# A change to a kernel

A Trainium2 kernel in Tile. Each change is traced through the code before it is run; then its result is given, and at the end why.

## The inputs

From the reference program:

~~~python
D_MODEL = 1024
BATCH = 1
SEQ = 512
DEPTH = 1
PLE_DIM = 256
D_POOL = 512
POOL_WINDOWS = (2, 4, 8, 16)
N_POOL_GROUPS = len(POOL_WINDOWS)
POOL_GROUP = D_POOL // N_POOL_GROUPS
D_ATTN = D_MODEL - D_POOL
N_HEADS = 8
HEAD_DIM = D_ATTN // N_HEADS
MOBA_BLOCK = 256
MOBA_TOPK = 3
Q_CHUNK = 32
NUM_BUCKETS = 32
MAX_DISTANCE = 128
D_FF = 2816
CONV_WIDTH = 3
EPS = 1e-6
D_IN = D_POOL + 3 * D_ATTN
kernel_name = "hybrid_pool_moba_convffn_block"
_drawn_inputs = setup_inputs
def setup_inputs(seed: int = 0) -> dict:
    key = jax.random.key(seed)
    ks = jax.random.split(key, 20)
    f32 = jnp.float32
    nrm = lambda k, shape, s: jax.random.normal(k, shape, f32) * s
    gain = lambda k: 1.0 + nrm(k, (DEPTH, D_MODEL), 0.05)
    return {
        "x": nrm(ks[0], (BATCH, SEQ, D_MODEL), 1.0),
        "p": nrm(ks[1], (DEPTH, BATCH, SEQ, PLE_DIM), 1.0),
        "rel_bias": nrm(ks[2], (NUM_BUCKETS, N_HEADS), 0.5),
        "g_mix_pre": gain(ks[3]),
        "g_mix_post": gain(ks[4]),
        "g_ffn_pre": gain(ks[5]),
        "g_ffn_post": gain(ks[6]),
        "w_in": nrm(ks[7], (DEPTH, D_MODEL, D_IN), D_MODEL ** -0.5),
        "w_pool": nrm(ks[8], (DEPTH, N_POOL_GROUPS, POOL_GROUP, POOL_GROUP), POOL_GROUP ** -0.5),
        "pool_scale": 1.0 + nrm(ks[9], (DEPTH, D_POOL), 0.1),
        "w_out": nrm(ks[10], (DEPTH, D_MODEL, D_MODEL), D_MODEL ** -0.5),
        "w_up": nrm(ks[11], (DEPTH, D_MODEL, 2 * D_FF), D_MODEL ** -0.5),
        "conv_w": nrm(ks[12], (DEPTH, CONV_WIDTH, D_FF), CONV_WIDTH ** -0.5),
        "conv_b": nrm(ks[13], (DEPTH, D_FF), 0.02),
        "w_down": nrm(ks[14], (DEPTH, D_FF, D_MODEL), D_FF ** -0.5),
        "w_ple": nrm(ks[15], (DEPTH, PLE_DIM, D_MODEL), PLE_DIM ** -0.5),
        "w_ple_gate": nrm(ks[16], (DEPTH, D_MODEL, D_MODEL), D_MODEL ** -0.5),
    }
def setup_inputs(seed=0):
    import zlib
    import numpy as np
    out = dict(_drawn_inputs(seed))
    spreads = {}
    factors = {'conv_b': 5.198}
    for name, (base, spread) in spreads.items():
        noise = np.random.default_rng([zlib.crc32(name.encode()), seed]).standard_normal(out[name].shape)
        drawn = base * np.exp(spread * noise) if base else spread * noise
        out[name] = __import__('jax').numpy.asarray(drawn.astype(out[name].dtype))
    for name, factor in factors.items():
        out[name] = (out[name] * factor).astype(out[name].dtype)
    return out
~~~

## The kernel

This version passes the check below.

~~~python
import math
from contextlib import ExitStack
import numpy as np
import concourse.bass as bass
import concourse.tile as tile
from concourse import mybir
from concourse._compat import with_exitstack
from concourse.masks import make_identity
F32 = mybir.dt.float32
F32R = mybir.dt.float32r
AF = mybir.ActivationFunctionType
ALU = mybir.AluOpType
PSUM = bass.MemoryType.PSUM
DRAM = bass.MemoryType.DRAM
P = 128
S = 512
D = 1024
NT = S // P
KD = D // P
PLE = 256
H = 8
DH = 64
FF = 2816
NF = FF // P
EPS = 1e-6
VW = 640
MASKED = 3.0e38
GELU_C = math.sqrt(2.0 / math.pi)
GELU_A = 0.044715
class _Weights:
    RAW, PAIRS = 2, 6
    def __init__(self, nc, pool):
        self.nc, self.pool = nc, pool
        self.chunks, self.raw, self.pairs = [], {}, {}
        self.loaded = self.split = self.used = 0
    def cols(self, w, col):
        self.chunks.append((w[:, col:col + 256].rearrange("(k p) c -> p k c", p=P), 2))
    def rows(self, w, k0, n, col, width):
        src = w[k0 * P:(k0 + n) * P, col:col + width]
        self.chunks.append((src.rearrange("(k p) c -> p k c", p=P), 1))
    def load(self, between=None):
        c = self.loaded
        src, _ = self.chunks[c]
        raw = self.pool.tile([P, 2048], F32, tag="raw", name=f"raw{c}", bufs=self.RAW)
        self.raw[c] = raw.rearrange("p (a b) -> p a b", a=src.shape[1])
        n = 2 if c < 2 else 1
        step = src.shape[1] // n
        for i in range(n):
            part = slice(i * step, (i + 1) * step)
            self.nc.sync.dma_start(self.raw[c][:, part, :], src[:, part, :])
            if between is not None:
                between(i)
        self.loaded += 1
    def ahead(self, n):
        while self.split < min(self.used + n, 2 * len(self.chunks)):
            c, s = divmod(self.split, 2)
            while self.loaded <= c:
                self.load()
            raw, axis = self.raw[c], self.chunks[c][1]
            half = raw.shape[axis] // 2
            part = slice(s * half, (s + 1) * half)
            view = raw[:, part, :] if axis == 1 else raw[:, :, part]
            pair = []
            for kind in "hl":
                t = self.pool.tile([P, 1024], F32R, tag="w" + kind, name=f"w{kind}{self.split}", bufs=self.PAIRS)
                pair.append(t.rearrange("p (a b) -> p a b", a=view.shape[1]))
            self.nc.scalar.copy(pair[0], view)
            self.nc.vector.tensor_sub(pair[1], view, pair[0].bitcast(F32))
            self.pairs[self.split] = pair
            self.split += 1
            if s == 1:
                del self.raw[c]
                while self.loaded < min(c + 1 + self.RAW, len(self.chunks)):
                    self.load()
    def take(self):
        self.ahead(1)
        self.used += 1
        return self.pairs.pop(self.used - 1)
@with_exitstack
def hybrid_layer(ctx, tc, x, p, rel_bias, g_mix_pre, g_mix_post, g_ffn_pre, g_ffn_post, w_in, w_pool,
                 pool_scale, w_out, w_up, conv_w, conv_b, w_down, w_ple, w_ple_gate, onehot, out):
    nc = tc.nc
    act, dve, pool, pe, sp = nc.scalar, nc.vector, nc.gpsimd, nc.tensor, nc.sync
    const = ctx.enter_context(tc.tile_pool(name="const", bufs=1))
    small = ctx.enter_context(tc.tile_pool(name="small", bufs=6))
    keep = ctx.enter_context(tc.tile_pool(name="keep", bufs=1))
    wts = ctx.enter_context(tc.tile_pool(name="wts", bufs=1))
    psum = ctx.enter_context(tc.tile_pool(name="psum", bufs=1, space=PSUM))
    dram = ctx.enter_context(tc.tile_pool(name="dram", bufs=1, space=DRAM))
    banks = {"mm": 2, "s": 3, "pt": 3}
    def bank(name, tag="mm"):
        return psum.tile([P, 512], F32, tag=tag, name=name, bufs=banks[tag])
    W = _Weights(nc, wts)
    for k0 in (0, 4):
        W.rows(w_in, k0, 4, 1536, 512)
    W.cols(w_in, 512)
    W.cols(w_in, 1024)
    W.cols(w_in, 0)
    W.cols(w_in, 768)
    W.cols(w_in, 1280)
    W.cols(w_in, 256)
    for n in range(2):
        for k0 in (0, 4):
            W.rows(w_out, k0, 4, 512 * n, 512)
    for fb in range(NF // 2):
        W.cols(w_up, 256 * fb)
        W.cols(w_up, FF + 256 * fb)
        if fb == 0:
            W.rows(w_ple, 0, 2, 0, D)
    for _ in range(2):
        for fb in range(NF // 2):
            W.rows(w_down, 2 * fb, 2, 0, D)
    for n in range(2):
        for k0 in (0, 4):
            W.rows(w_ple_gate, k0, 4, 512 * n, 512)
    def mm3(o, st, mv, first, last):
        pe.matmul(o, st[1], mv[0], start=first, stop=False)
        pe.matmul(o, st[0], mv[1], start=False, stop=False)
        pe.matmul(o, st[0], mv[0], start=False, stop=last)
    def split(pair, src):
        act.copy(pair[0], src)
        dve.tensor_sub(pair[1], src, pair[0].bitcast(F32))
    ident = const.tile([P, P], F32, name="ident")
    make_identity(nc, ident)
    mhalf = const.tile([P, 1], F32, name="mhalf")
    pool.memset(mhalf, -0.5)
    def gains(pl, g, name):
        t = pl.tile([P, D], F32, name=name)
        sp.dma_start(t, bass.AP(tensor=g.tensor, offset=g.offset, ap=[[0, P], [1, D]]))
        return t
    def mean_square(src, junk, name):
        ms = small.tile([P, 1], F32, tag="ms", name=name)
        act.activation(junk, src, AF.Square, scale=D ** -0.5, accum_out=ms)
        return ms
    def rstd_of(ms, name, add=EPS):
        r = small.tile([P, 1], F32, tag="rstd", name=name)
        pool.tensor_scalar(r, ms, add, None, op0=ALU.add)
        pool.tensor_tensor(out=r, in0=r, in1=mhalf, op=ALU.pow)
        return r
    hT = [keep.tile([P, NT, KD, P], F32R, name=f"hT{i}") for i in range(2)]
    def put_transposed(t, src, tag):
        for c in range(2):
            ps = bank(f"tr{t}_{c}", tag)
            for k in range(4):
                pe.transpose(ps[:, k * P:(k + 1) * P], src[:, (4 * c + k) * P:(4 * c + k + 1) * P], ident)
            split([q[:, t, 4 * c:4 * c + 4] for q in hT], ps.rearrange("p (k q) -> p k q", k=4))
    def h_moving(k, half=None):
        part = slice(0, NT) if half is None else slice(2 * half, 2 * half + 2)
        return [q[:, part, k, :] for q in hT]
    def h_stationary(t, k):
        return [q[:, t, k, :] for q in hT]
    def token_product(o, t, subs, ks, first, last, st):
        for k in ks:
            mm3(o, st(t, k), [q[:, k % 2, :] for q in subs[k // 2]], first and k == ks[0], last and k == ks[-1])
    ph1 = ExitStack()
    yt_pool = ph1.enter_context(tc.tile_pool(name="yt", bufs=1, side="right"))
    yT = [yt_pool.tile([P, KD, S], F32R, name=f"yT{i}") for i in range(2)]
    at = ExitStack()
    ap_ = at.enter_context(tc.tile_pool(name="attn", bufs=1, reuse_waits="tile"))
    V = ap_.tile([P, NT, H // 2, 2, 2, DH], F32R, name="V")
    T = ap_.tile([P, H, S], F32, name="T")
    early_ctx = ExitStack()
    early = early_ctx.enter_context(tc.tile_pool(name="early", bufs=1))
    ones = early.tile([1, P], F32, name="ones")
    pool.memset(ones, 1.0)
    g_row = early.tile([1, D], F32, name="g_row")
    xs = [early.tile([P, D], F32, name=f"xa{t}") for t in range(NT)]
    def load_x(t):
        sp.dma_start(xs[t], x[t * P:(t + 1) * P, :])
    sp.dma_start(g_row, bass.AP(tensor=g_mix_pre.tensor, offset=g_mix_pre.offset, ap=[[0, 1], [1, D]]))
    load_x(0)
    W.load(lambda i: load_x(1) if i == 1 else None)
    W.load(lambda i: load_x(2) if i == 1 else None)
    load_x(3)
    oh = early.tile([32, VW], F32, name="oh")
    sp.dma_start(oh, onehot)
    rb = early.tile([32, H], F32, name="rb")
    sp.dma_start(rb, rel_bias)
    g_ps = [bank(f"g_pre{c}", "s") for c in range(2)]
    for c in range(2):
        pe.matmul(g_ps[c], ones, g_row[:, c * 512:(c + 1) * 512], start=True, stop=True)
    hn = {}
    def first_norm(t):
        hn[t] = early.tile([P, D], F32, tag="hn", name=f"hn{t}", bufs=2)
        r = rstd_of(mean_square(xs[t], hn[t], f"msx{t}"), f"rx{t}")
        for c in range(2):
            part = slice(c * 512, (c + 1) * 512)
            dve.scalar_tensor_tensor(hn[t][:, part], xs[t][:, part], r, g_ps[c], op0=ALU.mult, op1=ALU.mult)
    vps = {}
    def keep_values(t):
        v = vps[t].rearrange("p (g e d) -> p g e d", e=2, d=DH)
        for e in range(2):
            split((V[:, t, :, e, e, :], V[:, t, :, e, 1 - e, :]), v[:, :, e, :])
    def value_part(t, ks, first, last):
        if first:
            vps[t] = bank(f"v{t}")
        token_product(vps[t], t, vsub, ks, first, last, h_stationary)
    vsub = []
    first_norm(0)
    W.ahead(1)
    put_transposed(0, hn[0], "pt")
    W.ahead(2)
    first_norm(1)
    vsub += [W.take() for _ in range(2)]
    value_part(0, range(4), True, False)
    vsub += [W.take() for _ in range(2)]
    put_transposed(1, hn[1], "pt")
    value_part(0, range(4, KD), False, True)
    first_norm(2)
    keep_values(0)
    put_transposed(2, hn[2], "pt")
    value_part(1, range(KD), True, True)
    first_norm(3)
    put_transposed(3, hn[3], "pt")
    W.ahead(2)
    keep_values(1)
    value_part(2, range(KD), True, True)
    keep_values(2)
    value_part(3, range(KD), True, True)
    keep_values(3)
    vb = early.tile([H, VW], F32, name="vb")
    for c in range(2):
        ps = bank(f"vb{c}", "s")
        pe.matmul(ps[:H, :VW // 2], rb, oh[:, c * VW // 2:(c + 1) * VW // 2], start=True, stop=True)
        act.mul(vb[:, c * VW // 2:(c + 1) * VW // 2], ps[:H, :VW // 2], -1.0)
    dve.memset(vb[:, S:], MASKED)
    scr = dram.tile([H, P, VW], F32, name="scr")
    sp.dma_start(scr, vb[:, None, :].to_broadcast([H, P, VW]))
    sp.dma_start(T, bass.AP(tensor=scr.tensor, offset=scr.offset + 127, ap=[[VW - 1, P], [P * VW, H], [1, S]]))
    early_ctx.close()
    ap2 = at.enter_context(tc.tile_pool(name="attn2", bufs=1, reuse_waits="tile"))
    wpool = ap2.tile([P, S], F32, tag="d", name="wpool", bufs=1).rearrange("p (g d) -> p g d", g=4)
    sp.dma_start(wpool, w_pool.rearrange("g c d -> c g d"))
    wp = [ap2.tile([P, 4, P], F32R, name=f"wp{i}") for i in range(2)]
    pscale = ap2.tile([P, 4], F32, name="pscale")
    with nc.allow_non_contiguous_dma(reason="512 values"):
        sp.dma_start(pscale, pool_scale.rearrange("(g p) -> p g", p=P))
    inv_count = ap2.tile([P, 16], F32, name="inv_count")
    pool.iota(inv_count, pattern=[[1, 16]], base=1, channel_multiplier=0, allow_small_or_imprecise_dtypes=True)
    dve.reciprocal(inv_count, inv_count)
    ub = [ap2.tile([P, 16 + S], F32, name=f"u{i}") for i in range(3)]
    for u in ub:
        pool.memset(u[:, :16], 0.0)
    def project(name, tag="mm"):
        w = W.take()
        ps = bank(name, tag)
        for k in range(KD):
            mm3(ps, [q[:, k, :] for q in w], h_moving(k), k == 0, k == KD - 1)
        W.ahead(3)
        return ps
    qT, kT, L = {}, {}, {}
    def query(hp):
        ps = project(f"q{hp}")
        qT[hp] = ap2.tile([P, S], F32, tag="qT", name=f"qT{hp}", bufs=2)
        act.mul(qT[hp], ps, -(DH ** -0.5))
    def key(hp):
        ps = project(f"k{hp}")
        kT[hp] = ap2.tile([P, S], F32, tag="kT", name=f"kT{hp}", bufs=2)
        act.copy(kT[hp], ps)
    place = {3: (0, 0, 768), 2: (1, 0, 384), 0: (1, 384, 0), 1: (2, 0, 128)}
    def scores(h):
        hp, e = divmod(h, 2)
        rows = slice(e * DH, (e + 1) * DH)
        bk = [bank(f"s{h}_{b}", "s") for b in range(3)]
        for i, (b, c, _) in place.items():
            n = (i + 1) * P
            pe.matmul(bk[b][:, c:c + n], qT[hp][rows, i * P:n], kT[hp][rows, :n], start=True, stop=True)
        L[h] = ap2.tile([P, 1280], F32, tag="L", name=f"L{h}", bufs=1)
        m = small.tile([P, 12], F32, tag="m", name=f"m{h}", bufs=2)
        for i, (b, c, o) in place.items():
            n = (i + 1) * P
            l = L[h][:, o:o + n]
            dve.tensor_tensor_reduce(out=l, in0=bk[b][:, c:c + n], in1=T[:, h, S - n:], scale=1.0, scalar=MASKED,
                                     op0=ALU.add, op1=ALU.min, accum_out=m[:, i:i + 1])
            act.activation(l, l, AF.Exp, bias=m[:, i:i + 1], scale=-1.0, accum_out=m[:, 4 + i:5 + i])
        dve.reciprocal(m[:, 8:], m[:, 4:8])
        for i, (b, c, o) in place.items():
            l = L[h][:, o:o + (i + 1) * P]
            dve.tensor_scalar_mul(l, l, m[:, 8 + i:9 + i])
    PT = [ap2.tile([P, 1408], F32R, name=f"PT{i}") for i in range(2)]
    pool.memset(ub[0], 0.0)
    for q in PT:
        act.copy(q[:, :P], ub[0][:, :P])
    groups = (((0, 0), (0, 1), (0, 2), (0, 3)), ((1, 1), (1, 2), (1, 3)), ((2, 2), (2, 3), (3, 3)))
    def transposes(h):
        at_ = P
        for b, blocks in enumerate(groups):
            ps = bank(f"pt{h}_{b}", "pt")
            for c, (j, i) in enumerate(blocks):
                o = place[i][2] + j * P
                pe.transpose(ps[:, c * P:(c + 1) * P], L[h][:, o:o + P], ident)
            n = len(blocks) * P
            split([q[:, at_:at_ + n] for q in PT], ps[:, :n])
            at_ += n
    def moving(q, j):
        if j < 3:
            o = (P, P + 512, P + 896)[j]
            return q[:, o:o + (NT - j) * P]
        return q.rearrange("p (a b) -> p a b", b=P)[:, 0::10, :]
    def values(h):
        hp, e = divmod(h, 2)
        ps = bank(f"o{h}", "pt")
        for j in range(NT):
            o = ps[:, min(j, 2) * P:]
            if j == 3:
                o = o.rearrange("p (a b) -> p a b", b=P)
            w = V[:, j, hp, e].rearrange("p a d -> p (a d)")
            for c in (1, 0):
                pe.matmul(o, w, moving(PT[c], j), start=j == 0 and c == 1, stop=j == NT - 1 and c == 0)
        rows = slice(e * DH, (e + 1) * DH)
        other = slice((1 - e) * DH, (2 - e) * DH)
        hi, lo = (q[rows, 4 + hp, :] for q in yT)
        t = ap2.tile([P, S], F32, tag="t", name=f"t{h}", bufs=1)
        act.copy(t[rows, :], ps[other, :])
        act.copy(hi, ps[rows, :])
        d = ap2.tile([P, S], F32, tag="d", name=f"d{h}", bufs=1)
        dve.tensor_sub(d[rows, :], ps[rows, :], hi.bitcast(F32))
        dve.tensor_add(lo, d[rows, :], t[rows, :])
    pooled = {}
    def pool_in(g):
        w = 2 << g
        ps = project(f"u{g}")
        act.copy(ub[0][:, 16:], ps)
        src = ub[0]
        for lvl in range(g + 1):
            nxt = ub[1 + lvl % 2]
            pool.tensor_tensor(out=nxt[:, 16:], in0=src[:, 16:], in1=src[:, 16 - (1 << lvl):16 + S - (1 << lvl)],
                               op=ALU.add)
            src = nxt
        pool.tensor_tensor(out=src[:, 16:16 + w], in0=src[:, 16:16 + w], in1=inv_count[:, :w], op=ALU.mult)
        pool.tensor_scalar(src[:, 16 + w:], src[:, 16 + w:], 1.0 / w, None, op0=ALU.mult)
        pooled[g] = ap2.tile([P, S], F32, tag="pd", name=f"pd{g}", bufs=2)
        pool.tensor_tensor(out=pooled[g], in0=src[:, 16:], in1=ub[0][:, 16:], op=ALU.subtract)
    def pool_mid(g):
        src = pooled[g]
        pooled[g] = [ap2.tile([P, S], F32R, tag=f"p{i}", name=f"p{i}_{g}", bufs=1) for i in range(2)]
        split(pooled[g], src)
    def pool_out(g, tag="mm"):
        mp = bank(f"mix{g}", tag)
        mm3(mp, [q[:, g, :] for q in wp], pooled[g], True, True)
        act.mul(yT[0][:, g, :], mp, pscale[:, g:g + 1])
        dve.scalar_tensor_tensor(yT[1][:, g, :], mp, pscale[:, g:g + 1], yT[0][:, g, :].bitcast(F32),
                                 op0=ALU.mult, op1=ALU.subtract)
    def y_stationary(t, k):
        return [q[:, k, t * P:(t + 1) * P] for q in yT]
    yb = {}
    part = (4, 5, 0, 1, 6)
    query(0)
    query(1)
    key(0)
    key(1)
    split(wp, wpool)
    scores(0)
    fills = {0: [lambda: pool_in(0)], 1: [lambda: pool_in(1)],
             2: [lambda: query(2), lambda: pool_out(0)],
             3: [lambda: query(3), lambda: key(2), lambda: pool_out(1)],
             4: [lambda: key(3)], 5: [lambda: pool_in(2)],
             6: [lambda: pool_in(3)]}
    after = {1: lambda: pool_mid(0), 2: lambda: pool_mid(1), 6: lambda: pool_mid(2)}
    for h in range(H - 1):
        for f in fills[h]:
            f()
        transposes(h)
        scores(h + 1)
        values(h)
        if h in after:
            after[h]()
    wo = []
    def out_part(t, n, ks, first, last):
        if first:
            yb[t, n] = bank(f"y{t}_{n}", "mm" if t < 2 else "s")
        token_product(yb[t, n], t, wo, ks, first, last, y_stationary)
    wo = [W.take() for _ in range(4)]
    out_part(0, 0, part, True, False)
    transposes(H - 1)
    pool_out(2, "pt")
    out_part(1, 0, part, True, False)
    values(H - 1)
    pool_mid(3)
    out_part(2, 0, part, True, False)
    pool_out(3, "pt")
    out_part(3, 0, part, True, False)
    at.close()
    res = ctx.enter_context(tc.tile_pool(name="res", bufs=1, reuse_waits="tile"))
    X = [res.tile([P, D], F32, name=f"x{t}") for t in range(NT)]
    E = res.tile([P, NT, D], F32, name="ple")
    op_ = ph1.enter_context(tc.tile_pool(name="outp", bufs=1, side="right", reuse_waits="tile"))
    g_post = gains(op_, g_mix_post, "g_mix_post")
    g_pre = gains(op_, g_ffn_pre, "g_ffn_pre")
    for t in range(NT):
        sp.dma_start(X[t], x[t * P:(t + 1) * P, :])
    pin = res.tile([P, NT, PLE], F32, name="pin")
    sp.dma_start(pin, p.rearrange("(t q) c -> q t c", q=P))
    cw = res.tile([P, 4, NF], F32, name="cw")
    with nc.allow_non_contiguous_dma(reason="11k values, once"):
        sp.dma_start(cw[:, :3, :], conv_w.rearrange("w (f p) -> p w f", p=P))
        sp.dma_start(cw[:, 3, :], conv_b.rearrange("(f p) -> p f", p=P))
    ya = [op_.tile([P, D], F32, tag="ya", name=f"ya{t}", bufs=4) for t in range(NT)]
    s0 = []
    for t in range(NT):
        out_part(t, 0, (2, 3, 7), False, True)
        if t == NT - 1:
            wo = [W.take() for _ in range(4)]
            W.ahead(1)
        junk = op_.tile([P, D], F32, tag="hn", name=f"junk{t}", bufs=2)
        ms = mean_square(yb[t, 0], junk[:, :512], f"msy{t}_0")
        s = op_.tile([P, 1], F32, tag="s0", name=f"s0_{t}", bufs=NT)
        pool.tensor_scalar(s, ms, EPS, None, op0=ALU.add)
        s0.append(s)
        dve.tensor_mul(ya[t][:, :512], yb[t, 0], g_post[:, :512])
        if t < NT - 1:
            W.ahead(2)
    def second_norm(t, n=0):
        hn = op_.tile([P, D], F32, tag="hn", name=f"h2n{t}", bufs=2)
        ms = mean_square(yb[t, 1], hn[:, :512], f"msy{t}_1")
        dve.tensor_mul(ya[t][:, 512:], yb[t, 1], g_post[:, 512:])
        r = rstd_of(ms, f"ry{t}", s0[t])
        dve.scalar_tensor_tensor(X[t], ya[t], r, X[t], op0=ALU.mult, op1=ALU.add)
        ms = mean_square(X[t], hn, f"msh{t}")
        dve.tensor_mul(ya[t], X[t], g_pre)
        r = rstd_of(ms, f"rh{t}")
        W.ahead(n)
        dve.tensor_scalar_mul(hn, ya[t], r)
        return hn
    hn = [None] * NT
    low, high = range(4), range(4, KD)
    out_part(0, 1, range(KD), True, True)
    W.ahead(2)
    hn[0] = second_norm(0)
    out_part(1, 1, range(KD), True, True)
    hn[1] = second_norm(1)
    out_part(2, 1, low, True, False)
    put_transposed(0, hn[0], "pt")
    out_part(2, 1, high, False, True)
    hn[2] = second_norm(2)
    out_part(3, 1, low, True, False)
    put_transposed(1, hn[1], "pt")
    out_part(3, 1, high, False, True)
    W.ahead(3)
    hn[3] = second_norm(3, 4)
    c_ = {}
    def gate_post(f, pg):
        c0 = cp.tile([P, S], F32, tag="c0", name=f"c0_{f}")
        act.activation(c0, pg, AF.Identity, bias=cw[:, 3, f:f + 1], scale=cw[:, 2, f:f + 1])
        dve.scalar_tensor_tensor(c0[:, 1:], pg[:, :S - 1], cw[:, 1, f:f + 1], c0[:, 1:], op0=ALU.mult, op1=ALU.add)
        dve.scalar_tensor_tensor(c0[:, 2:], pg[:, :S - 2], cw[:, 0, f:f + 1], c0[:, 2:], op0=ALU.mult, op1=ALU.add)
        sq = cp.tile([P, S], F32, tag="sq", name=f"sq_{f}")
        act.square(sq, c0)
        dve.tensor_scalar(sq, sq, GELU_A * GELU_C, GELU_C, op0=ALU.mult, op1=ALU.add)
        dve.tensor_mul(sq, sq, c0)
        act.activation(sq, sq, AF.Tanh)
        dve.scalar_tensor_tensor(c0, sq, 1.0, c0, op0=ALU.add, op1=ALU.mult)
        c_[f] = c0
    def value_post(f, pv):
        dve.scalar_tensor_tensor(M[:, f, :], c_.pop(f), 0.5, pv, op0=ALU.mult, op1=ALU.mult)
    first = []
    def up_half(i, half):
        w, ps = first[i]
        for k in range(KD):
            mm3(ps[:, half * 256:(half + 1) * 256], [q[:, k, :] for q in w], h_moving(k, half), k == 0, k == KD - 1)
    for i in range(4):
        first.append((W.take(), bank(f"up{i}", "mm" if i < 2 else "s")))
        if i == 1:
            put_transposed(2, hn[2], "pt")
        if i == 3:
            put_transposed(3, hn[3], "pt")
            W.ahead(2)
        up_half(i, 0)
    ph1.close()
    late = ExitStack()
    lp = late.enter_context(tc.tile_pool(name="late", bufs=1, reuse_waits="tile"))
    M = lp.tile([P, NF, S], F32, name="M")
    dn_ctx = ExitStack()
    dp = dn_ctx.enter_context(tc.tile_pool(name="down", bufs=2, side="right", reuse_waits="tile"))
    g_post = gains(dp, g_ffn_post, "g_ffn_post")
    m_ = {}
    def m_split(i):
        if i < 2 * NF and i not in m_:
            pair, f = divmod(i, NF)
            m_[i] = [dp.tile([P, 2 * P], F32R, tag=f"m{c}", name=f"m{c}_{i}", bufs=3) for c in "hl"]
            split(m_[i], M[:, f, 2 * pair * P:2 * (pair + 1) * P])
    cp_ctx = ExitStack()
    cp = cp_ctx.enter_context(tc.tile_pool(name="conv", bufs=2, side="right", reuse_waits="tile"))
    for i, (post, f) in enumerate(((gate_post, 0), (gate_post, 1), (value_post, 0), (value_post, 1))):
        up_half(i, 1)
        W.ahead(min(3 + i, 5))
        post(f, first[i][1])
    pT = [cp.tile([P, 2, S], F32R, name=f"pT{i}", bufs=1) for i in range(2)]
    we = [W.take() for _ in range(2)]
    for k in range(2):
        ps = bank(f"trp{k}", "pt")
        for t in range(NT):
            pe.transpose(ps[:, t * P:(t + 1) * P], pin[:, t, k * P:(k + 1) * P], ident)
        split([q[:, k, :] for q in pT], ps)
    def embedding(t, n):
        ps = bank(f"e{t}_{n}", "pt")
        for k in range(2):
            mm3(ps, [q[:, k, t * P:(t + 1) * P] for q in pT], [q[:, 0, n * 512:(n + 1) * 512] for q in we[k]],
                k == 0, k == 1)
        act.copy(E[:, t, n * 512:(n + 1) * 512], ps)
    tags = ("mm", "s", "mm", "s", "s")
    u = 0
    for fb in range(1, NF // 2):
        for post in (gate_post, value_post):
            for f in (2 * fb, 2 * fb + 1):
                post(f, project(f"{post.__name__[:4]}{f}", tags[u % 5]))
                if f == NF - 1 and post is gate_post:
                    for c in range(3):
                        m_split(c)
                if u < 4:
                    embedding(u, 0)
                    embedding(u, 1)
                u += 1
    cp_ctx.close()
    zp = dn_ctx.enter_context(tc.tile_pool(name="down2", bufs=2, side="right", reuse_waits="tile"))
    def third_norm(t, acc):
        z = zp.tile([P, D], F32, tag="z", name=f"z{t}")
        ms = [mean_square(acc[n], z[:, n * 512:(n + 1) * 512], f"msd{t}_{n}") for n in range(2)]
        yield
        s = small.tile([P, 1], F32, tag="s1", name=f"s1_{t}")
        pool.tensor_scalar(s, ms[0], EPS, None, op0=ALU.add)
        r = rstd_of(ms[1], f"rd{t}", s)
        for n in range(2):
            dve.tensor_mul(z[:, n * 512:(n + 1) * 512], acc[n], g_post[:, n * 512:(n + 1) * 512])
            yield
        dve.scalar_tensor_tensor(X[t], z, r, X[t], op0=ALU.mult, op1=ALU.add)
        yield
        put_transposed(t, X[t], "mm" if t < 2 else "s")
        yield
    def steps(gens):
        for g in gens:
            yield from g
    todo = iter(())
    for pair in range(2):
        t0 = 2 * pair
        tg = ("mm", "mm", "s", "s") if pair == 0 else ("s", "pt", "pt", "pt")
        acc = [[bank(f"d{t0 + a}_{n}", tg[2 * a + n]) for n in range(2)] for a in range(2)]
        for f in range(NF):
            i = pair * NF + f
            for c in range(3):
                m_split(i + c)
            w = W.take()
            m = m_.pop(i)
            m_[i] = None
            for a in range(2):
                for n in range(2):
                    mm3(acc[a][n], [q[:, a * P:(a + 1) * P] for q in m], [q[:, 0, n * 512:(n + 1) * 512] for q in w],
                        f == 0, f == NF - 1)
            W.ahead(4)
            next(todo, None)
        todo = steps([third_norm(t0 + a, acc[a]) for a in range(2)])
    gp = dn_ctx.enter_context(tc.tile_pool(name="gatep", bufs=3, side="right", reuse_waits="tile"))
    def gate_out(t, c0, width, ps):
        cols = slice(c0, c0 + width)
        sg = gp.tile([P, width], F32, tag="sg", name=f"sg{t}_{c0}")
        act.activation(sg, ps, AF.Sigmoid)
        dve.tensor_mul(sg, sg, E[:, t, cols])
        dve.tensor_add(sg, sg, X[t][:, cols])
        sp.dma_start(out[t * P:(t + 1) * P, cols], sg)
    for _ in range(4):
        next(todo)
    wq = [W.take() for _ in range(4)]
    for n in range(2):
        for t in range(NT):
            ps = bank(f"g{t}_{n}")
            if n and t == NT - 1:
                for c in range(0, 512, 256):
                    sub = [[q[:, :, c:c + 256] for q in w] for w in wq]
                    token_product(ps[:, c:c + 256], t, sub, range(KD), True, True, h_stationary)
                    gate_out(t, n * 512 + c, 256, ps[:, c:c + 256])
                continue
            token_product(ps, t, wq, range(KD), True, True, h_stationary)
            if n == 0 and t < 2:
                next(todo)
                if t == 0:
                    for _ in range(4):
                        next(todo)
            if n == 0 and t == NT - 1:
                wq = [W.take() for _ in range(4)]
            elif n == 0 and t:
                W.ahead(2)
            gate_out(t, n * 512, 512, ps)
    dn_ctx.close()
    late.close()
def _bias_onehot():
    n = np.arange(S - 1, -1, -1)
    nf = np.maximum(n, 1).astype(np.float32)
    large = 16 + (np.log(nf / np.float32(16)) / np.float32(math.log(8.0)) * np.float32(16)).astype(np.int32)
    bucket = np.where(n < 16, n, np.minimum(large, 31))
    oh = np.zeros((32, VW), np.float32)
    oh[bucket, np.arange(S)] = 1.0
    return oh
_INS = ["x", "p", "rel_bias", "g_mix_pre", "g_mix_post", "g_ffn_pre", "g_ffn_post", "w_in", "w_pool",
        "pool_scale", "w_out", "w_up", "conv_w", "conv_b", "w_down", "w_ple", "w_ple_gate"]
_LEAD = {"x": 1, "p": 2, "rel_bias": 0}
def kernel(**inputs):
    import concourse.bacc as bacc
    from concourse.bass_utils import run_bass_kernel_spmd
    nc = bacc.Bacc("TRN2", target_bir_lowering=False, num_devices=1)
    arrays, args = {}, []
    def add(name, a):
        arrays[f"in_{name}"] = a
        args.append(nc.dram_tensor(f"in_{name}", a.shape, mybir.dt.from_np(a.dtype), kind="ExternalInput").ap())
    for name in _INS:
        a = np.ascontiguousarray(inputs[name])
        add(name, a.reshape(a.shape[_LEAD.get(name, 1):]))
    add("onehot", _bias_onehot())
    out = nc.dram_tensor("out", (S, D), F32, kind="ExternalOutput").ap()
    with tile.TileContext(nc) as tc:
        with tc.manual_schedule():
            hybrid_layer(tc, *args, out)
    r = run_bass_kernel_spmd(nc, [arrays], core_ids=[0])
    return r.results[0]["out"].reshape(1, S, D)
~~~

## The check

Each version is built for the chip and then run in the instruction-level simulator with its race detector on. The run must end, and the outputs must be finite and agree with the reference within bounds. A version can fail by a data race, a semaphore race, a deadlock, NaN or inf, wrong values, a read of memory that it has not written, or a refusal by the build. The simulator fills memory that was never written with NaN and refuses most reads of bytes that still belong to an earlier tile. Tile gives a tile its slot at its first write; tiles of one tag take their slots in the order in which the code first writes them, while other ready work may be reordered; a deadlock over slots is found when the kernel is built.

## Change 1, to the kernel above

~~~diff
--- before.py
+++ after.py
@@ -122,11 +122,14 @@
         dve.tensor_sub(pair[1], src, pair[0].bitcast(F32))
     ident = const.tile([P, P], F32, name="ident")
     make_identity(nc, ident)
+    cols = const.tile([P, 4 * NF + 4], F32, name="cols")
+    cw = cols[:, :4 * NF].rearrange("p (w f) -> p w f", w=4)
+    pscale = cols[:, 4 * NF:]
     mhalf = const.tile([P, 1], F32, name="mhalf")
     pool.memset(mhalf, -0.5)
     def gains(pl, g, name):
         t = pl.tile([P, D], F32, name=name)
-        sp.dma_start(t, bass.AP(tensor=g.tensor, offset=g.offset, ap=[[0, P], [1, D]]))
+        pool.dma_start(t, bass.AP(tensor=g.tensor, offset=g.offset, ap=[[0, P], [1, D]]))
         return t
     def mean_square(src, junk, name):
         ms = small.tile([P, 1], F32, tag="ms", name=name)
@@ -173,9 +176,14 @@
     W.load(lambda i: load_x(2) if i == 1 else None)
     load_x(3)
     oh = early.tile([32, VW], F32, name="oh")
-    sp.dma_start(oh, onehot)
+    act.dma_start(oh, onehot)
     rb = early.tile([32, H], F32, name="rb")
-    sp.dma_start(rb, rel_bias)
+    act.dma_start(rb, rel_bias)
+    rows = early.tile([4 * NF + 4, P], F32, name="rows")
+    act.dma_start(rows[:3 * NF], conv_w.rearrange("w (f p) -> (w f) p", p=P))
+    act.dma_start(rows[3 * NF:4 * NF], conv_b.rearrange("(f p) -> f p", p=P))
+    act.dma_start(rows[4 * NF:], pool_scale.rearrange("(g p) -> g p", p=P))
+    W.load()
     g_ps = [bank(f"g_pre{c}", "s") for c in range(2)]
     for c in range(2):
         pe.matmul(g_ps[c], ones, g_row[:, c * 512:(c + 1) * 512], start=True, stop=True)
@@ -199,54 +207,55 @@
     first_norm(0)
     W.ahead(1)
     put_transposed(0, hn[0], "pt")
+    vb = early.tile([H, VW], F32, name="vb")
+    vb_ps = [bank(f"vb{c}") for c in range(2)]
+    for c in range(2):
+        pe.matmul(vb_ps[c][:H, :VW // 2], rb, oh[:, c * VW // 2:(c + 1) * VW // 2], start=True, stop=True)
     W.ahead(2)
     first_norm(1)
     vsub += [W.take() for _ in range(2)]
     value_part(0, range(4), True, False)
     vsub += [W.take() for _ in range(2)]
     put_transposed(1, hn[1], "pt")
+    for c in range(2):
+        act.mul(vb[:, c * VW // 2:(c + 1) * VW // 2], vb_ps[c][:H, :VW // 2], -1.0)
+    pool.memset(vb[:, S:], MASKED)
     value_part(0, range(4, KD), False, True)
     first_norm(2)
     keep_values(0)
     put_transposed(2, hn[2], "pt")
     value_part(1, range(KD), True, True)
+    scr = dram.tile([H, P, VW], F32, name="scr")
+    sp.dma_start(scr, vb[:, None, :].to_broadcast([H, P, VW]))
+    sp.dma_start(T, bass.AP(tensor=scr.tensor, offset=scr.offset + 127, ap=[[VW - 1, P], [P * VW, H], [1, S]]))
     first_norm(3)
     put_transposed(3, hn[3], "pt")
+    ps = bank("rows", "pt")
+    pe.transpose(ps[:, :4 * NF + 4], rows, ident[:4 * NF + 4, :4 * NF + 4])
+    act.copy(cols, ps[:, :4 * NF + 4])
     W.ahead(2)
     keep_values(1)
     value_part(2, range(KD), True, True)
     keep_values(2)
     value_part(3, range(KD), True, True)
     keep_values(3)
-    vb = early.tile([H, VW], F32, name="vb")
-    for c in range(2):
-        ps = bank(f"vb{c}", "s")
-        pe.matmul(ps[:H, :VW // 2], rb, oh[:, c * VW // 2:(c + 1) * VW // 2], start=True, stop=True)
-        act.mul(vb[:, c * VW // 2:(c + 1) * VW // 2], ps[:H, :VW // 2], -1.0)
-    dve.memset(vb[:, S:], MASKED)
-    scr = dram.tile([H, P, VW], F32, name="scr")
-    sp.dma_start(scr, vb[:, None, :].to_broadcast([H, P, VW]))
-    sp.dma_start(T, bass.AP(tensor=scr.tensor, offset=scr.offset + 127, ap=[[VW - 1, P], [P * VW, H], [1, S]]))
     early_ctx.close()
     ap2 = at.enter_context(tc.tile_pool(name="attn2", bufs=1, reuse_waits="tile"))
     wpool = ap2.tile([P, S], F32, tag="d", name="wpool", bufs=1).rearrange("p (g d) -> p g d", g=4)
     sp.dma_start(wpool, w_pool.rearrange("g c d -> c g d"))
     wp = [ap2.tile([P, 4, P], F32R, name=f"wp{i}") for i in range(2)]
-    pscale = ap2.tile([P, 4], F32, name="pscale")
-    with nc.allow_non_contiguous_dma(reason="512 values"):
-        sp.dma_start(pscale, pool_scale.rearrange("(g p) -> p g", p=P))
     inv_count = ap2.tile([P, 16], F32, name="inv_count")
     pool.iota(inv_count, pattern=[[1, 16]], base=1, channel_multiplier=0, allow_small_or_imprecise_dtypes=True)
     dve.reciprocal(inv_count, inv_count)
     ub = [ap2.tile([P, 16 + S], F32, name=f"u{i}") for i in range(3)]
     for u in ub:
         pool.memset(u[:, :16], 0.0)
-    def project(name, tag="mm"):
+    def project(name, tag="mm", n=3):
         w = W.take()
         ps = bank(name, tag)
         for k in range(KD):
             mm3(ps, [q[:, k, :] for q in w], h_moving(k), k == 0, k == KD - 1)
-        W.ahead(3)
+        W.ahead(n)
         return ps
     qT, kT, L = {}, {}, {}
     def query(hp):
@@ -319,7 +328,7 @@
     pooled = {}
     def pool_in(g):
         w = 2 << g
-        ps = project(f"u{g}")
+        ps = project(f"u{g}", n=4 if g == 3 else 3)
         act.copy(ub[0][:, 16:], ps)
         src = ub[0]
         for lvl in range(g + 1):
@@ -388,13 +397,10 @@
     g_post = gains(op_, g_mix_post, "g_mix_post")
     g_pre = gains(op_, g_ffn_pre, "g_ffn_pre")
     for t in range(NT):
-        sp.dma_start(X[t], x[t * P:(t + 1) * P, :])
-    pin = res.tile([P, NT, PLE], F32, name="pin")
-    sp.dma_start(pin, p.rearrange("(t q) c -> q t c", q=P))
-    cw = res.tile([P, 4, NF], F32, name="cw")
-    with nc.allow_non_contiguous_dma(reason="11k values, once"):
-        sp.dma_start(cw[:, :3, :], conv_w.rearrange("w (f p) -> p w f", p=P))
-        sp.dma_start(cw[:, 3, :], conv_b.rearrange("(f p) -> p f", p=P))
+        pool.dma_start(X[t], x[t * P:(t + 1) * P, :])
+    pT = [res.tile([P, 2, S], F32R, name=f"pT{i}") for i in range(2)]
+    pin = op_.tile([P, NT, PLE], F32, name="pin")
+    pool.dma_start(pin, p.rearrange("(t q) c -> q t c", q=P))
     ya = [op_.tile([P, D], F32, tag="ya", name=f"ya{t}", bufs=4) for t in range(NT)]
     s0 = []
     for t in range(NT):
@@ -425,6 +431,11 @@
     hn = [None] * NT
     low, high = range(4), range(4, KD)
     out_part(0, 1, range(KD), True, True)
+    for k in range(2):
+        ps = bank(f"trp{k}", "pt")
+        for t in range(NT):
+            pe.transpose(ps[:, t * P:(t + 1) * P], pin[:, t, k * P:(k + 1) * P], ident)
+        split([q[:, k, :] for q in pT], ps)
     W.ahead(2)
     hn[0] = second_norm(0)
     out_part(1, 1, range(KD), True, True)
@@ -440,17 +451,20 @@
     hn[3] = second_norm(3, 4)
     c_ = {}
     def gate_post(f, pg):
-        c0 = cp.tile([P, S], F32, tag="c0", name=f"c0_{f}")
+        c0 = cp.tile([P, S], F32, tag="c0", name=f"c0_{f}", bufs=3)
         act.activation(c0, pg, AF.Identity, bias=cw[:, 3, f:f + 1], scale=cw[:, 2, f:f + 1])
         dve.scalar_tensor_tensor(c0[:, 1:], pg[:, :S - 1], cw[:, 1, f:f + 1], c0[:, 1:], op0=ALU.mult, op1=ALU.add)
         dve.scalar_tensor_tensor(c0[:, 2:], pg[:, :S - 2], cw[:, 0, f:f + 1], c0[:, 2:], op0=ALU.mult, op1=ALU.add)
+        c_[f] = c0
+        return lambda: gelu(f)
+    def gelu(f):
+        c0 = c_[f]
         sq = cp.tile([P, S], F32, tag="sq", name=f"sq_{f}")
         act.square(sq, c0)
         dve.tensor_scalar(sq, sq, GELU_A * GELU_C, GELU_C, op0=ALU.mult, op1=ALU.add)
         dve.tensor_mul(sq, sq, c0)
         act.activation(sq, sq, AF.Tanh)
         dve.scalar_tensor_tensor(c0, sq, 1.0, c0, op0=ALU.add, op1=ALU.mult)
-        c_[f] = c0
     def value_post(f, pv):
         dve.scalar_tensor_tensor(M[:, f, :], c_.pop(f), 0.5, pv, op0=ALU.mult, op1=ALU.mult)
     first = []
@@ -481,17 +495,14 @@
             split(m_[i], M[:, f, 2 * pair * P:2 * (pair + 1) * P])
     cp_ctx = ExitStack()
     cp = cp_ctx.enter_context(tc.tile_pool(name="conv", bufs=2, side="right", reuse_waits="tile"))
+    rest = lambda: None
     for i, (post, f) in enumerate(((gate_post, 0), (gate_post, 1), (value_post, 0), (value_post, 1))):
         up_half(i, 1)
         W.ahead(min(3 + i, 5))
-        post(f, first[i][1])
-    pT = [cp.tile([P, 2, S], F32R, name=f"pT{i}", bufs=1) for i in range(2)]
+        more = post(f, first[i][1])
+        rest()
+        rest = more or (lambda: None)
     we = [W.take() for _ in range(2)]
-    for k in range(2):
-        ps = bank(f"trp{k}", "pt")
-        for t in range(NT):
-            pe.transpose(ps[:, t * P:(t + 1) * P], pin[:, t, k * P:(k + 1) * P], ident)
-        split([q[:, k, :] for q in pT], ps)
     def embedding(t, n):
         ps = bank(f"e{t}_{n}", "pt")
         for k in range(2):
@@ -503,7 +514,9 @@
     for fb in range(1, NF // 2):
         for post in (gate_post, value_post):
             for f in (2 * fb, 2 * fb + 1):
-                post(f, project(f"{post.__name__[:4]}{f}", tags[u % 5]))
+                ps = project(f"{post.__name__[:4]}{f}", tags[u % 5])
+                rest()
+                rest = post(f, ps) or (lambda: None)
                 if f == NF - 1 and post is gate_post:
                     for c in range(3):
                         m_split(c)
@@ -549,6 +562,7 @@
             W.ahead(4)
             next(todo, None)
         todo = steps([third_norm(t0 + a, acc[a]) for a in range(2)])
+    late.close()
     gp = dn_ctx.enter_context(tc.tile_pool(name="gatep", bufs=3, side="right", reuse_waits="tile"))
     def gate_out(t, c0, width, ps):
         cols = slice(c0, c0 + width)
@@ -581,7 +595,6 @@
                 W.ahead(2)
             gate_out(t, n * 512, 512, ps)
     dn_ctx.close()
-    late.close()
 def _bias_onehot():
     n = np.arange(S - 1, -1, -1)
     nf = np.maximum(n, 1).astype(np.float32)
~~~

### Trace

1. Hunks in order.
- `cols` [128, 92] in `const`, with views `cw` and `pscale`; `gains` DMA moves to the GpSimd queue.
- `oh`, `rb` loads move to `act`; new `rows` [92, 128]; a third `W.load()` (tag "raw", bufs 2).
- `vb` matmuls move up, from tag "s" to tag "mm" (2 banks); `act.mul` and the memset come later; `scr`/`T` DMAs move up; `rows` is transposed through tag "pt" into `cols`; the old `pscale` load goes; `project` gains `n`.
- `pool_in(3)` splits 4 ahead (tags "wh"/"wl", bufs 6).
- `X`, `pin` loads move to GpSimd; `pT` to `res`, `pin` to `op_`; the old `cw` load goes.
- `pin` transposes move after `out_part(0, 1, ...)`.
- `gate_post` is cut; `gelu` is deferred; `c0` bufs 3.
- Both loops call the deferred `rest()`.
- `late.close()` moves before `gatep`.

2. `rows` and `cols`. `rows[:66]` holds `conv_w` as (w f), `rows[66:88]` holds `conv_b`, `rows[88:92]` holds `pool_scale`: all 92 partitions are written. The transpose gives `ps[p, r] = rows[r, p]` with a 92×92 identity, so `cw[:, w, f]` is column w·22+f, `cw[:, 3, f]` is 66+f, and `pscale` is 88+g. The values equal the removed loads. `act.copy(cols, ...)` comes before `pool_out(0)`, the first reader. Bank "rows" follows tr3_0 and tr3_1 as the third "pt" tile, and earlier ones are already read by `split`.

3. The third `W.load()`. It allocates raw2 while raw0 and raw1 hold both slots, so its `sp` DMA waits for raw0's release. raw0 is read by splits 0 and 1 (`W.ahead(1)`, `W.ahead(2)`) on `act` and `dve`. Do these need anything behind raw2 on `sp`? `g_row`, the four `xs`, raw0 and raw1 are issued before it, and `oh`, `rb`, `rows` now go on `act`. Nothing needed sits behind it. With `loaded` = 3, the test `loaded < min(c + 1 + RAW, ...)` = 3 after split 1 loads nothing more, so the chunk numbering is unchanged.

4. The "mm" banks. `banks = {"mm": 2, ...}` and `bank` defaults to `tag="mm"`. Order of first writes: vb0 and vb1 by `pe.matmul(vb_ps[c][:H, :VW // 2], ...)`, taking both slots. Next, `value_part(0, range(4), True, False)` does `vps[0] = bank("v0")`, a third "mm" tile. Its first matmul needs vb0's slot. vb0 is released only after its reader, `act.mul(vb[:, 0:320], vb_ps[0]...)`. In the code that line follows `put_transposed(1, hn[1], "pt")`. In the passing code each `vb` bank was read directly after its matmul.

5. The queues around that wait. The kernel is traced under `tc.manual_schedule()`, so the order written is taken as the order on each engine.
- `pe`: vb0, vb1, v0 for k = 0..3 (12 matmuls), then the transposes tr1_0 and tr1_1.
- `act`: split 1 copy, Square for x1, split 2 and 3 copies (from `W.take()`), the copies of `split` for tr1_0 and tr1_1, then `act.mul` of vb0.
The Trainium skill, "PSUM — Partial Sum Buffer", states that the ScalarE queue is strict FIFO and that matmuls start and complete in program order. The chain is then: v0's first matmul waits for vb0's release; the release waits for `act.mul`; `act.mul` stands behind `act.copy(hT..., tr1_0)`; that copy waits for the tr1_0 transposes; those stand on `pe` behind v0's first matmul. That is a cycle. Does a line break it? No third "mm" slot exists: 2 + 3 + 3 = 8 banks are all assigned. The one way out is the scheduler moving the ready `act.mul` ahead of the copy, or the "pt" transposes ahead of the stalled v0 matmul. The code of `manual_schedule` is not printed. The many hand interleavings (`W.ahead`, `fills`, the generator steps) suggest that written order is kept. In written order this is a deadlock over slots.

6. `vb`, `scr`, `T`. `act.mul` writes columns 0..639, `pool.memset(vb[:, S:], MASKED)` overwrites 512..639 in SBUF, legal for GpSimd, and Tile orders the overlap. On `sp`, raw4 is issued at split 5, after the `scr` and `T` DMAs; raw3 ahead of them waits for split 3, which is earlier on `act` and `dve`. No further cycle arises here.

7. Weight pairs. Takes before `pool_in(3)`: 4 `vsub`, 4 query/key, then u0, u1, q2, q3, k2, k3, u2, u3, so `used` = 16. `W.ahead(4)` splits up to pair 19; pairs 0..15 have had their matmuls issued. Live pairs are 16..19, four of six. The following `wo` takes exactly these.

8. `pin` and `pT`. `pin` (4 KiB per partition) and `pT` (2 × 4 KiB) swap pools: `res` grows by about 4 KiB less the old `cw`, `op_` by 4 KiB, `cp` loses 8 KiB and gains 2 KiB for `c0`. The peak total cannot be formed reliably across both sides. `pin` is read before `ph1.close()`; `pT` is written in full for k = 0, 1 before `embedding`. Banks trp0 and trp1 are read at once by `split`. The GpSimd DMAs have no cast and no transpose, and the broadcast is on the source.

9. Deferred `gelu`, first loop. i=0: gate 0, rest = gelu 0. i=1: gate 1, run gelu 0. i=2: `value_post(0)` pops `c_[0]`, which gelu 0 finished; then gelu 1 runs on `c_[1]`, still present. i=3: `value_post(1)` reads the finished c0. The return of `value_post` is None, so `rest` becomes empty.

10. Second loop, fb=1: gate 2; project gate 3, gelu 2, gate 3; project value 2, gelu 3, value 2; value 3. `rest()` precedes `post`, so each `c_[f]` is finished before its pop; fb=10 ends the same with f = 20, 21. At most two `c0` tiles are live of three. `m_split(0..2)` reads `M[:, 0..2]`, written long before.

11. `late.close()`. The last `m_split` reading `M` is i = 43, inside the pair loop. `todo` uses `zp`, `X`, `g_post`, none from `late`. `late` is the latest pool on its side, so the closing order holds.

12. Weighing. Steps 2, 3 and 6 to 11 show no fault, with the space total left open. Step 5 shows a cycle at the very start: v0 waits for an "mm" bank whose reader is queued on `act` behind a copy that needs `pe` work queued behind v0. It holds whenever written order is kept, and only reordering by the scheduler would dissolve it. The forecast is a deadlock over the "mm" slots, found at the build.

Verdict before the run: it deadlocks (chance of passing: 22 in 100).

### Result

The version deadlocked.

~~~text
DeadlockException: Deadlock detected!
Tile v0_172 (needed by I-173, InstMatmult from kernel.py::117) is waiting for a slot of tag 'mm' of pool 'psum' (bufs=2); all of that tag's slots are held by vb0_156, vb1_157.
If the tiles on a line above must be live at the same time, raise bufs= for their tag or give some of them another tag.
  line 622, in kernel: with tile.TileContext(nc) as tc:
~~~

## Trying a fix

Step 5 found this cycle: the message's `v0_172`, needed by matmul I-173, waits while `vb0_156` and `vb1_157` hold both slots of `mm` (bufs=2). The cycle opens if their `act.mul` readers precede the `tr1` copies on `act`, so both move directly behind their matmuls.

~~~diff
--- before.py
+++ after.py
@@ -212,4 +212,5 @@
     for c in range(2):
         pe.matmul(vb_ps[c][:H, :VW // 2], rb, oh[:, c * VW // 2:(c + 1) * VW // 2], start=True, stop=True)
+        act.mul(vb[:, c * VW // 2:(c + 1) * VW // 2], vb_ps[c][:H, :VW // 2], -1.0)
     W.ahead(2)
     first_norm(1)
@@ -218,6 +219,4 @@
     vsub += [W.take() for _ in range(2)]
     put_transposed(1, hn[1], "pt")
-    for c in range(2):
-        act.mul(vb[:, c * VW // 2:(c + 1) * VW // 2], vb_ps[c][:H, :VW // 2], -1.0)
     pool.memset(vb[:, S:], MASKED)
     value_part(0, range(4, KD), False, True)
~~~

Each `act.mul` now needs only `rb`, `oh` and work written before `v0`, so `vb0` and `vb1` free their banks for `v0` and `v1`. The memset still follows both writes of `vb`. No tile or byte is added. What remains is a fault hidden behind the first one; the recount of the later queues and slots finds none, so a pass is likely. Chance of passing: 85 in 100.

The patched version passed the check.

The run confirms that the deadlock is gone and that it hid no second fault the check can find; the patched version was not run on a chip. The patch cures the fault. "both move" asks too much: `vb0`'s reader alone would free the bank for `v0`. It gives up the later place of the two `act.mul` lines, so `act` now waits for the `vb` matmuls before split 1.

## Why change 1 failed

The rule comes from the code and the message: a tag holds at most `bufs` live tiles, and a slot is freed only when its tile's last use is done. That use must not wait, through data or queue order, for the write that is stalled on the slot. Before the change, the `vb` banks had tag "s", apart from the "mm" tiles, and each was read straight after its matmul.

On a chip. The build stops while the instructions are being ordered, so no program exists and nothing reaches a chip.

The trace in hindsight. Steps 4 and 5 decided it: they named the tag, the waiting tile and its holders before the build did. Step 5 rested on `manual_schedule`, whose code is left out; the result settles that no reordering freed a slot.

Step 7 says "Takes before `pool_in(3)`" come to 16; they come to 15, and 16 includes the take of `pool_in(3)` itself. Step 2 calls bank "rows" "the third "pt" tile"; it is the ninth, after tr0_0 to tr3_1. Neither count touches the outcome.

The space total left open in step 8 is settled by the patched version, which passed with the same SBUF tiles. The trace named no second fault, and the run showed none.

To carry over. When a change moves a tile's first write away from its last use, or gives the tile another tag, count the tiles of that tag that are live at once against `bufs`. If the slots run out, check whether the use that frees a slot waits, through data or queue order, for the stalled write.
